# A change to a kernel

A Trainium2 kernel in Tile. Each change is traced through the code before it is run; then its result is given, and at the end why.

## The inputs

From the reference program:

~~~python
D_MODEL = 1024
BATCH = 1
SEQ = 256
DEPTH = 2
CHUNK = 64
N_MIXERS = 2
N_CONV_LAYERS = (DEPTH + 1) // 2
N_MLA_LAYERS = DEPTH // 2
D_FF = 2816
FFN_RES_WEIGHT = 0.5
CONV_WIDTH = 31
N_HEADS = 8
QK_NOPE = 128
QK_ROPE = 64
V_HEAD = 128
Q_LORA = 512
KV_LORA = 256
ROPE_THETA = 10000.0
Q_BLOCK = 128
RMS_EPS = 1e-6
POS_OFFSET_MAX = 65536
DEPTH_2 = 1
HEAD_DIM = 64
A_Q_HEADS = 8
A_KV_HEADS = 2
A_GROUP = A_Q_HEADS // A_KV_HEADS
WINDOW = 128
BLOCK = 128
B_HEADS = 4
B_VDIM = 2 * HEAD_DIM
A_WIDTH = A_Q_HEADS * HEAD_DIM
B_WIDTH = B_HEADS * B_VDIM
D_FF_2 = 256 * ((8 * D_MODEL // 3 + 255) // 256)
EPS = 1e-6
N_MOD = 9
NEG = -1e30
SPLIT_SIZES = (
    A_Q_HEADS * HEAD_DIM,
    A_KV_HEADS * HEAD_DIM,
    A_KV_HEADS * HEAD_DIM,
    B_HEADS * 2 * HEAD_DIM,
    B_HEADS * 2 * HEAD_DIM,
    B_HEADS * B_VDIM,
    D_MODEL,
    D_MODEL,
)
IN_COLS = sum(SPLIT_SIZES)
SPLIT_POINTS = tuple(int(v) for v in np.cumsum(SPLIT_SIZES)[:-1])
def setup_inputs(seed=0):
    out = dict(first_inputs(seed))
    for name, value in second_inputs(seed + 1).items():
        if name != "x":
            out[name + "_2"] = value
    return out
def setup_inputs(seed=0):
    import zlib
    import numpy as np
    out = dict(_drawn_inputs(seed))
    spreads = {}
    factors = {'ffn_norm1': 4.725,
     'mix_norm': 4.169,
     'ffn_norm2': 5.732,
     'conv_norm': 3.846,
     'mla_q_norm': 8.0,
     'mla_kv_norm': 8.0,
     'final_norm': 2.741,
     'b_mod_2': 3.325,
     'norm_ffn1_2': 8.0,
     'norm_mix_2': 8.0,
     'qn_a_2': 22.528,
     'kn_a_2': 22.292,
     'sink_a_2': 8.0,
     'qn_b_2': 8.0,
     'kn_b_2': 8.0,
     'lam_q1_2': 64.0,
     'lam_k1_2': 64.0,
     'lam_q2_2': 8.0,
     'lam_k2_2': 8.0,
     'subln_b_2': 64.0,
     'norm_ffn2_2': 24.612}
    for name, (base, spread) in spreads.items():
        noise = np.random.default_rng([zlib.crc32(name.encode()), seed]).standard_normal(out[name].shape)
        drawn = base * np.exp(spread * noise) if base else spread * noise
        out[name] = __import__('jax').numpy.asarray(drawn.astype(out[name].dtype))
    for name, factor in factors.items():
        out[name] = (out[name] * factor).astype(out[name].dtype)
    return out
~~~

## The kernel

This version passes the check below. Parts that the changes do not touch are left out, as marked.

~~~python
from contextlib import ExitStack, contextmanager
import numpy as np
import concourse.bass as bass
import concourse.tile as tile
from concourse import mybir
from concourse.masks import make_identity
from concourse._compat import with_exitstack
F32 = mybir.dt.float32
F32R = mybir.dt.float32r
BF16 = mybir.dt.bfloat16
I32 = mybir.dt.int32
AF = mybir.ActivationFunctionType
ALU = mybir.AluOpType
AX = mybir.AxisListType
PSUM = bass.MemoryType.PSUM
P = 128
S = 256
D = 1024
NF = 11
UN = 2048
KW = 31
EPS = 1e-6
LAM0 = 0.8 - 0.6 * 1.0
NEG = -1e30
R_RAW, R_HI, R_LO, R_W2 = 4, 16, 16, 8
class Build:
    def __init__(self, ctx, tc, a):
        self.tc, self.nc, self.a = tc, tc.nc, a
        pool = lambda name, **kw: ctx.enter_context(tc.tile_pool(name=name, bufs=1, **kw))
        self.sb = pool("sb")
        self.ps = pool("ps", space=PSUM)
        self.pinned = False
        self.last = None
        self.n = 0
        self.gtag = "wk"
        self.flip = 0
    def t(self, shape, dt=F32, tag=None, bufs=1, pool=None):
        self.n += 1
        return (pool or self.sb).tile(shape, dt, tag=tag, bufs=bufs, name=f"{tag}_{self.n}")
    def bank(self, shape=(P, 512), tag="wk", dt=F32):
        return self.t(list(shape), dt, tag=tag, bufs=4, pool=self.ps)
    def small(self, w=1):
        return self.t([P, w], tag=f"sm{w}", bufs=8)
    def raw(self, src, w=UN, step=UN):
        r = self.t([P, UN], tag="raw", bufs=R_RAW)
        for i in range(0, w, step):
            s = slice(i, min(i + step, w))
            self.nc.sync.dma_start(out=r[:, s], in_=src[:, s])
        return r
    def unit(self, src, n=512, pool=None):
        r = self.raw(src, 4 * n)
        return [self.piece(r, i, n, pool) for i in range(4)]
    def piece(self, r, i, n=512, pool=None):
        hi = self.t([P, 512], F32R, tag="whi", bufs=R_W2 if pool else R_HI, pool=pool)
        lo = self.t([P, 512], F32R, tag="wlo", bufs=R_W2 if pool else R_LO, pool=pool)
        u = hi[:, :n], lo[:, :n]
        self.split(*u, r[:, i * n : i * n + n])
        return u
    def split(self, hi, lo, src, scale=None):
        nc = self.nc
        if scale is None:
            i = nc.scalar.copy(hi, src)
            j = nc.vector.tensor_tensor(out=lo, in0=src, in1=hi.bitcast(F32), op=ALU.subtract)
        else:
            i = nc.scalar.mul(hi, src, scale)
            j = nc.vector.scalar_tensor_tensor(
                out=lo, in0=src, scalar=scale, in1=hi.bitcast(F32), op0=ALU.mult, op1=ALU.subtract
            )
        self.last = i, j
    @contextmanager
    def in_turn(self):
        with ExitStack() as s:
            for i in self.last:
                s.enter_context(self.tc.issue_after(i.ins))
            yield
    def pin(self, i):
        return self.tc.keep_in_program_order(i) if self.pinned else i
    def matmul(self, *args, **kw):
        return self.pin(self.nc.tensor.matmul(*args, **kw))
    def transpose(self, out, src, ident):
        return self.pin(self.nc.tensor.transpose(out, src, ident))
    def mm3(self, out, a, b, start, stop):
        mm = self.matmul
        mm(out, a[0], b[0], start=start, stop=False)
        mm(out, a[0], b[1], start=False, stop=False)
        mm(out, a[1], b[0], start=False, stop=stop)
    def bcast(self, src, w, tag, bufs=1, pool=None):
        t = self.t([P, w], tag=tag, bufs=bufs, pool=pool)
        self.nc.sync.dma_start(out=t, in_=src.partition_broadcast(P))
        return t
    def rsqrt_mean(self, ssq, n, w=1):
        v = self.small(w)
        self.nc.vector.tensor_scalar(
            out=v, in0=ssq, scalar1=1.0 / n, scalar2=EPS, op0=ALU.mult, op1=ALU.add
        )
        return self.pow_half(v, w)
    def pow_half(self, v, w=1):
        r = self.small(w)
        self.nc.gpsimd.tensor_tensor(
            out=r, in0=v, in1=self.mhalf[:, :1].to_broadcast([P, w]), op=ALU.pow
        )
        return r
    def sum_squares(self, src, n, scale=1.0):
        ssq = self.small()
        junk = self.t([P, 512], tag="junk").bitcast(BF16)
        self.nc.scalar.activation(junk[:, :n], src, AF.Square, scale=scale, accum_out=ssq)
        return ssq
    def rstd(self, src, n, scale=1.0):
        return self.rsqrt_mean(self.sum_squares(src, n, scale), n)
    def rstd_row(self, h):
        nc = self.nc
        a, b = (self.sum_squares(h[:, q * 512 : q * 512 + 512], 512) for q in range(2))
        v = self.small()
        nc.vector.tensor_scalar(
            out=v, in0=a, scalar1=1.0 / D, scalar2=EPS, op0=ALU.mult, op1=ALU.add
        )
        nc.vector.scalar_tensor_tensor(
            out=v, in0=b, scalar=1.0 / D, in1=v, op0=ALU.mult, op1=ALU.add
        )
        return self.pow_half(v)
    def transposed(self, src, nk, hi, lo):
        for k0 in range(0, nk, 4):
            m = min(4, nk - k0)
            pt = self.bank((P, 4, P))
            for k in range(m):
                self.transpose(
                    pt[:, k, :], src[:, (k0 + k) * P : (k0 + k + 1) * P], self.ident
                )
            self.split(hi[:, k0 : k0 + m, :], lo[:, k0 : k0 + m, :], pt[:, :m, :])
    def gained(self, src, x, gain, banks=2, tag="wk"):
        pt = [self.bank((P, 4, P), tag=tag) for _ in range(banks)]
        at = lambda k: pt[k % banks][:, k // banks, :]
        for k in range(8):
            self.transpose(at(k), src[:, k * P : k * P + P], self.ident)
        return [
            lambda k=k: self.split(x[0][:, k, :], x[1][:, k, :], at(k), gain[:, k : k + 1])
            for k in range(8)
        ]
    def xpair(self, t):
        return (
            self.t([P, 8, P], F32R, tag=f"xh{t}"),
            self.t([P, 8, P], F32R, tag=f"xl{t}"),
        )
    def turn_in(self, t, y, gain=None):
        def post():
            self.x[t] = x = self.xpair(t)
            if gain is None:
                return self.transposed(y, 8, *x)
            for split in self.gained(y, x, gain):
                split()
        return post
    def flush(self):
        for post in self.pending:
            post()
        self.pending = []
    def prep(self, t, gain):
        self.rs[t] = self.rstd_row(self.h[t])
        return self.turn_in(t, self.h[t], gain)
    def start(self, units, gain):
        nc, x = self.nc, self.a["x"]
        dma = nc.sync.dma_start
        raw, pieces = [], [[], []]
# ... lines 163 to 168 left out
        self.x = [self.xpair(t) for t in range(2)]
        def split(*steps):
            for f in steps:
                with self.in_turn() if self.last else ExitStack():
                    f()
        def piece(i):
            return lambda: pieces[i].append(self.piece(raw[i], len(pieces[i])))
# ... lines 176 to 181 left out
        ps = [self.cols(0, pieces, 512, ks=range(4))]
# ... lines 183 to 185 left out
        ps.append(self.cols(1, pieces, 512, ks=range(4)))
# ... lines 187 to 191 left out
    def warm_pe(self, n):
        ps = self.bank()
        for _ in range(n):
            self.matmul(ps, self.zeros[:, :P], self.zeros, start=True, stop=True)
    def scaled(self, y, src, scale):
        for q in range(2):
            s = slice(q * 512, q * 512 + 512)
            self.nc.vector.tensor_mul(y[:, s], src[:, s], scale[:, s])
    def shifted(self, y, r, shift):
        for q in range(2):
            s = slice(q * 512, q * 512 + 512)
            self.nc.vector.scalar_tensor_tensor(
                out=y[:, s], in0=y[:, s], scalar=r[:, :1], in1=shift[:, s],
                op0=ALU.mult, op1=ALU.add,
            )
    def prep_mod(self, t, scale, shift):
        y = self.t([P, D], tag="y", bufs=2)
        r = self.rstd_row(self.h[t])
        self.scaled(y, self.h[t], scale)
        self.shifted(y, r, shift)
        self.rs[t] = None
        return self.turn_in(t, y)
    def between(self, t, scale, shift):
        nc = self.nc
        y = self.t([P, D], tag="y", bufs=2)
# ... lines 217 to 235 left out
    def cols(self, t, units, n, ps=None, ks=range(8)):
        if ps is None:
            ps = self.bank(tag=self.gtag)
        for k in ks:
            a = tuple(x[:, k, :] for x in self.x[t])
            self.mm3(ps[:, :n], a, units[k // 4][k % 4], k == 0, k == 7)
        return ps
    def rows(self, acc, a, unit, start, stop):
        for nh in range(2):
            for kk in range(2):
                self.mm3(
                    acc[nh], tuple(x[:, kk, :] for x in a), unit[2 * kk + nh],
                    start and kk == 0, stop and kk == 1,
                )
    def ffn(self, w, finish, after, mid=None, slow=False, begun=None):
        nc, tc = self.nc, self.tc
        with tc.tile_pool(name=f"ffn{self.n}", bufs=1) as fp:
# ... lines 253 to 256 left out
            def up(j):
                u[j] = [self.unit(w[3 * j + i]) for i in range(2)]
            def down_in(j):
                w2[j] = self.unit(w[3 * j + 2], pool=fp)
            def load(j):
                up(j)
                down_in(j)
            def gate(j, t, ps):
                sc = 1.0 if self.rs[t] is None else self.rs[t][:, :1]
                sg = self.t([P, 256], tag="sg", bufs=2, pool=fp)
                nc.scalar.activation(sg, ps[:, :256], AF.Silu, scale=sc)
                g[j, t] = self.t([P, 256], tag="gg", bufs=3, pool=fp)
                nc.vector.scalar_tensor_tensor(
                    out=g[j, t], in0=ps[:, 256:], scalar=sc, in1=sg, op0=ALU.mult, op1=ALU.mult
                )
            def gu(j, t):
                gate(j, t, self.cols(t, u[j], 512))
            def turn(j, t):
                hi = self.t([P, 2, P], F32R, tag=f"gh{t}", bufs=2, pool=fp)
                lo = self.t([P, 2, P], F32R, tag=f"gl{t}", bufs=2, pool=fp)
                self.transposed(g[j, t], 2, hi, lo)
                g[j, t] = hi, lo
            def down(j, t):
                self.rows(acc[t], g[j, t], w2[j], j == 0, j == NF - 1)
# ... lines 281 to 334 left out
            if slow:
                post()
    def out_rows(self, x, units, finish, after, mid=None):
        acc, done, post = {}, [0, 0], []
        def step(order):
            for c in order:
                if c in "pm":
                    (post[0] if c == "p" else mid)()
                    continue
                t = int(c)
                if t not in acc:
                    acc[t] = [self.bank(tag="acc") for _ in range(2)]
                i = done[t]
                z = tuple(v[:, 2 * i : 2 * i + 2] for v in x[t])
                self.rows(acc[t], z, units[i], i == 0, i == 3)
                done[t] += 1
                if i == 3:
                    finish(t, acc[t])
                    (self.pending if t else post).append(after(t))
        return step
    def add_whole(self, t, acc):
        for nh in range(2):
            s = slice(nh * 512, nh * 512 + 512)
            self.nc.vector.tensor_add(self.h[t][:, s], acc[nh], self.h[t][:, s])
    def add_half(self, t, acc):
        for nh in range(2):
            s = slice(nh * 512, nh * 512 + 512)
            self.nc.vector.scalar_tensor_tensor(
                out=self.h[t][:, s], in0=acc[nh], scalar=0.5, in1=self.h[t][:, s],
                op0=ALU.mult, op1=ALU.add,
            )
    def setup(self):
        nc, a = self.nc, self.a
        self.h = [self.t([P, D], tag=f"h{t}") for t in range(2)]
        self.x, self.rs, self.pending = {}, {}, []
        self.zeros = self.t([P, 1024], BF16, tag="y", bufs=2)[:, :512]
        nc.vector.memset(self.zeros, 0.0)
        self.ident = self.t([P, P], tag="ident")
        make_identity(nc, self.ident)
        self.mhalf = self.t([P, 1], tag="mhalf")
        nc.gpsimd.memset(self.mhalf, -0.5)
        self.warm(AF.Silu)
        ones = self.t([P, P], tag="ones")
        nc.gpsimd.memset(ones, 1.0)
        self.ones = ones
        self.onesr = self.t([P, P], F32R, tag="onesr")
        nc.vector.tensor_copy(self.onesr, ones)
        self.identb = self.t([P, P], BF16, tag="identb")
        nc.vector.tensor_copy(self.identb, self.ident)
    def warm(self, func):
        w = self.small()
        self.nc.scalar.activation(w, self.mhalf, func)
    def gain(self, name):
        g = self.t([P, 8], tag="gcol", bufs=2)
        self.nc.sync.dma_start(out=g, in_=self.a[name])
        return g
    def copy(self, out, src):
        self.flip ^= 1
        if self.flip:
            self.nc.scalar.copy(out, src)
        else:
            self.nc.vector.tensor_copy(out, src)
    def rotary(self):
        nc, a = self.nc, self.a
        pos_i = self.t([P, 4], I32, tag="pos_i")
        for i, name in enumerate(("positions", "positions_2")):
            nc.sync.dma_start(
                out=pos_i[:, 2 * i : 2 * i + 2], in_=a[name][0].rearrange("(t p) -> p t", p=P)
            )
# ... lines 404 to 406 left out
        with self.tc.tile_pool(name="rot", bufs=1) as rp:
# ... lines 408 to 415 left out
            nc.vector.tensor_scalar(
                out=k, in0=ang, scalar1=0.15915494309189535, scalar2=big, op0=ALU.mult, op1=ALU.add
            )
            nc.vector.tensor_scalar(out=k, in0=k, scalar1=big, scalar2=None, op0=ALU.subtract)
            c1, c2 = 6.28125, 253.0 / 131072.0
            c3 = 6.283185307179586 - c1 - c2
            src = ang
            for c in (c1, c2, c3):
                nc.vector.scalar_tensor_tensor(
                    out=r, in0=k, scalar=-c, in1=src, op0=ALU.mult, op1=ALU.add
                )
                src = r
            lim = 3.1415925
            nc.vector.tensor_scalar(
                out=r, in0=r, scalar1=lim, scalar2=-lim, op0=ALU.min, op1=ALU.max
            )
            self.sin = self.t([P, 2, 2, 32], tag="sin")
            self.cos = self.t([P, 2, 2, 32], tag="cos")
            nc.scalar.activation(self.sin.rearrange("p a b c -> p (a b c)"), r, AF.Sin)
            nc.vector.scalar_tensor_tensor(
                out=k, in0=r, scalar=-1.0, in1=r, op0=ALU.mult, op1=ALU.max
            )
            nc.vector.tensor_scalar(
                out=k, in0=k, scalar1=-1.0, scalar2=1.5707963267948966, op0=ALU.mult, op1=ALU.add
            )
            nc.scalar.activation(self.cos.rearrange("p a b c -> p (a b c)"), k, AF.Sin)
    def conv(self, after):
        nc, tc, a = self.nc, self.tc, self.a
        with tc.tile_pool(name="conv", bufs=1) as cp:
            T = lambda shape, tag, dt=F32, bufs=1: self.t(shape, dt, tag=tag, bufs=bufs, pool=cp)
            wdw = T([P, 8, KW], "wdw")
            nc.sync.dma_start(out=wdw, in_=a["dw"])
            gch = T([P, 8], "gch")
            nc.sync.dma_start(out=gch, in_=a["conv_g"])
            pad = KW - 1
            ut = T([P, 8, pad + S], "ut")
            nc.gpsimd.memset(ut[:, :, :pad], 0.0)
            vt = T([P, 8, S], "vt")
            def taps_pe(c):
                ps = self.bank()
                for k in range(KW):
                    dg = T([P, P], "dg", bufs=4)
                    nc.scalar.activation(dg, self.ident, AF.Copy, scale=wdw[:, c, k : k + 1])
                    self.matmul(
                        ps[:, :S], dg, ut[:, c, k : k + S], start=k == 0, stop=k == KW - 1
                    )
                nc.scalar.copy(vt[:, c, :], ps[:, :S])
            def taps_dve(cs):
                for k in range(KW):
                    for c in cs:
                        v, src, w = vt[:, c, :], ut[:, c, k : k + S], wdw[:, c, k : k + 1]
                        if k == 0:
                            nc.scalar.activation(v, src, AF.Copy, scale=w)
                        else:
                            nc.vector.scalar_tensor_tensor(
                                out=v, in0=src, scalar=w, in1=v, op0=ALU.mult, op1=ALU.add
                            )
            us, un, half = {}, {}, {}
            def load(j):
                un[j] = [self.unit(a["pw1"][2 * j + i]) for i in range(2)]
            def glu(j, t):
                ps = self.cols(t, un[j], 512)
                if t not in half:
                    half[t] = self.small()
                    nc.vector.tensor_scalar(
                        out=half[t], in0=self.rs[t], scalar1=0.5, scalar2=None, op0=ALU.mult
                    )
                r = half[t][:, :1]
                sg = T([P, 256], "sg", bufs=2)
                nc.scalar.activation(sg, ps[:, 256:], AF.Tanh, scale=r)
                us[j, t] = T([P, 256], "u", bufs=4)
                nc.scalar.mul(us[j, t], ps[:, :256], r)
                nc.vector.scalar_tensor_tensor(
                    out=us[j, t], in0=sg, scalar=1.0, in1=us[j, t], op0=ALU.add, op1=ALU.mult
                )
            def turn(j, t):
                pt = self.bank((P, 4, P))
                for c in range(2):
                    self.transpose(pt[:, c, :], us[j, t][:, c * P : c * P + P], self.ident)
                nc.scalar.copy(
                    ut[:, 2 * j : 2 * j + 2, pad + t * P : pad + t * P + P], pt[:, :2, :]
                )
            load(0)
            load(1)
            glu(0, 0)
            glu(1, 0)
            self.flush()
            turn(0, 0)
            glu(0, 1)
            turn(1, 0)
            glu(1, 1)
            turn(0, 1)
            for j in (2, 3):
                load(j)
                glu(j, 0)
                turn(j - 1, 1)
                glu(j, 1)
                turn(j, 0)
            ssq = [self.bank(tag="acc") for _ in range(2)]
            ms = T([P, 2], "ms")
            squared = []
            def squares(c):
                sq = T([P, S], "sq", bufs=4)
                nc.scalar.activation(sq, vt[:, c, :], AF.Square)
                squared.append(c)
                for t in range(2):
                    self.matmul(
                        ssq[t][:, :1], sq[:, t * P : t * P + P], self.ones[:, :1],
                        start=len(squared) == 1, stop=len(squared) == 8,
                    )
            taps_pe(3)
            turn(3, 1)
            taps_pe(5)
            taps_dve((0, 1))
            for c in (0, 1, 3):
                squares(c)
            taps_pe(7)
            taps_dve((2, 4, 6))
            for c in (5, 2, 4, 6, 7):
                squares(c)
            uw = [self.unit(a["pw2"][0])]
            rb = T([P, S], "rb")
            prb = self.bank()
            for t in range(2):
                nc.vector.tensor_scalar(
                    out=ms[:, t : t + 1], in0=ssq[t][:, :1], scalar1=1.0 / D, scalar2=EPS,
                    op0=ALU.mult, op1=ALU.add,
                )
            r = self.pow_half(ms, 2)
            for t in range(2):
                rr = T([P, P], "rr", bufs=2)
                nc.vector.tensor_scalar(
                    out=rr, in0=self.ones, scalar1=r[:, t : t + 1], scalar2=None, op0=ALU.mult
                )
                self.matmul(
                    prb[:, t * P : t * P + P], rr, self.ident, start=True, stop=True
                )
            nc.vector.tensor_copy(rb, prb[:, :S])
            zh, zl = T([P, 8, S], "zh", F32R), T([P, 8, S], "zl", F32R)
            zs = [[z[:, :, t * P : t * P + P] for z in (zh, zl)] for t in range(2)]
            for c in range(8):
                z = T([P, S], "z", bufs=3)
                nc.vector.tensor_mul(z, vt[:, c, :], rb)
                nc.scalar.activation(z, z, AF.Silu, scale=gch[:, c : c + 1])
                self.split(zh[:, c, :], zl[:, c, :], z)
                if c == 1:
                    spread = self.last[1]
            with self.tc.issue_after(spread.ins):
                uw += [self.unit(a["pw2"][i]) for i in range(1, 4)]
            self.out_rows(zs, uw, self.add_whole, after)("0101001p1")
    def rope(self, out, x, cc, ss, heads, tmp):
        nc = self.nc
        v = lambda ap: ap.rearrange("p (h f d) -> p h f d", h=heads, f=2)
        bc = lambda tab, i: tab[:, i : i + 1, :].to_broadcast([P, heads, 32])
        for i in range(2):
            nc.vector.tensor_tensor(
                out=v(out)[:, :, i, :], in0=v(x)[:, :, i, :], in1=bc(cc, i), op=ALU.mult
            )
            nc.vector.tensor_tensor(
                out=v(tmp)[:, :, i, :], in0=v(x)[:, :, 1 - i, :], in1=bc(ss, i), op=ALU.mult
            )
        nc.vector.tensor_add(out, out, tmp)
    def to_heads(self, dst, src, t, m):
        pt = self.bank((P, 4, P))
        for i in range(m):
            self.transpose(pt[:, i, :], src[:, i * P : i * P + P], self.ident)
        self.copy(dst[:, :m, t * P : t * P + P], pt[:, :m, :])
    def mla(self, after):
        nc, tc, a = self.nc, self.tc, self.a
        mm = self.matmul
        scale = float((128 + 64) ** -0.5)
        with tc.tile_pool(name="mla", bufs=1) as mp:
            T = lambda shape, tag, dt=F32, bufs=1: self.t(shape, dt, tag=tag, bufs=bufs, pool=mp)
            gq = self.bcast(a["mla_q_norm"][0], 512, "gq", pool=mp)
            gkv = self.bcast(a["mla_kv_norm"][0], 256, "gkv", pool=mp)
            neg = T([1, 64], "neg", BF16)
            nc.gpsimd.memset(neg, NEG)
            early = T([1, P], "early", BF16)
            nc.gpsimd.memset(early[:, :64], 1.0)
            nc.gpsimd.memset(early[:, 64:], 0.0)
            ss = T([P, 2, 2, 32], "ss")
            cc = T([P, 2, 2, 32], "cc")
# ... lines 598 to 608 left out
            self.gtag = "acc"
            ua = [self.unit(a["wa"][i]) for i in range(2)]
            ub = [self.unit(a["wa"][2 + i], 320) for i in range(2)]
            uq = self.unit(a["wq_rope"][0])
            uv = self.unit(a["wkv"][1])
            def latent(t, src, g, n, dst):
                r = self.rs[t][:, :1]
                both = self.small()
                nc.vector.tensor_mul(both, self.rstd(src, n, scale=r), r)
                c = self.t([P, D], tag="y", bufs=2)
                nc.vector.scalar_tensor_tensor(
                    out=c[:, :n], in0=src, scalar=both[:, :1], in1=g, op0=ALU.mult, op1=ALU.mult
                )
                s = slice(t * P, t * P + P)
                return lambda: self.transposed(
                    c[:, :n], n // P, dst[0][:, :, s], dst[1][:, :, s]
                )
            def in_q(t):
                return latent(t, self.cols(t, ua, 512)[:, :512], gq, 512, cq)
            def in_kv(t):
                pb = self.cols(t, ub, 320)
                turn = latent(t, pb[:, :256], gkv, 256, ckv)
                kx = T([P, 64], "kx")
                nc.scalar.mul(kx, pb[:, 256:320], self.rs[t][:, :1])
# ... lines 633 to 636 left out
                def post():
                    turn()
                    self.to_heads(krt, kr, t, 1)
                return post
            def q_rope(t):
                ps = self.bank(tag="acc")
                for k in range(4):
                    self.mm3(
                        ps, tuple(x[:, k, t * P : t * P + P] for x in cq), uq[k], k == 0, k == 3
                    )
                qr = self.t([P, D], tag="y", bufs=2)[:, :512]
                tmp = self.t([P, 512], tag="junk")
                self.rope(qr, ps, cc[:, t], ss[:, t], 8, tmp)
                return lambda: self.to_heads(qrt, qr, t, 4)
            v = [T([P, D], f"v{t}") for t in range(2)]
            def values_in(t):
                for nh in range(2):
                    ps = self.bank(tag="acc")
                    for k in range(2):
                        self.mm3(
                            ps, tuple(x[:, k, t * P : t * P + P] for x in ckv),
                            uv[2 * k + nh], k == 0, k == 1,
                        )
                    self.copy(v[t][:, nh * 512 : nh * 512 + 512], ps)
            def head_t(dst, hd, piece, nk, x):
                ps = self.bank((P, 2, S), tag="acc")
                o = hd % 4 * P
                for k in range(nk):
                    self.mm3(
                        ps[:, 0, :], tuple(w[:, o : o + P] for w in piece(k)),
                        tuple(c[:, k, :] for c in x), k == 0, k == nk - 1,
                    )
                self.copy(dst[:, hd, :], ps[:, 0, :])
# ... lines 670 to 693 left out
            def query(hd):
                head_t(qnt, hd, lambda k: un[hd // 4][k], 4, cq)
            def softmax(hd):
# ... lines 697 to 731 left out
                pr[hd] = p
            def turn(hd):
                pt = self.bank((P, 4, P))
                for i in range(3):
                    self.transpose(pt[:, i, :], pr[hd][:, i * P : i * P + P], self.ident)
                pts[hd] = T([P, 3, P], "pT", bufs=2)
                self.copy(pts[hd], pt[:, :3, :])
            def values(hd):
                po = self.bank(tag="acc" if hd < 4 else "wk")
                hs = slice(hd * P, hd * P + P)
                mm(po[:, :S], v[0][:, hs], pts[hd][:, :2, :], start=True, stop=False)
                mm(po[:, P:S], v[1][:, hs], pts[hd][:, 2, :], start=False, stop=True)
                for t in range(2):
                    s = slice(t * P, t * P + P)
                    self.split(xs[t][0][:, hd, :], xs[t][1][:, hd, :], po[:, s])
# ... lines 747 to 771 left out
    def mod_setup(self, ctx):
        nc, a = self.nc, self.a
        c = self.t([P, 8], tag="c")
        nc.sync.dma_start(out=c, in_=a["c"])
        self.cact = self.t([P, 8], tag="cact")
        nc.scalar.activation(self.cact, c, AF.Silu)
        dram = ctx.enter_context(
            self.tc.tile_pool(name="mods", bufs=1, space=bass.MemoryType.DRAM)
        )
        self.mods = [dram.tile([1, 512], F32, name=f"mod{i}") for i in range(18)]
# ... lines 782 to 784 left out
        acc = self.t([P, 512], tag="macc", pool=self.fp)
# ... lines 786 to 801 left out
        ps = self.bank()
        self.matmul(ps, self.onesr, hi, start=True, stop=False)
        self.matmul(ps, self.onesr, lo, start=False, stop=True)
# ... lines 805 to 820 left out
    def mod_load(self, part, which):
        v = self.t([P, D], tag=("msh", "msc", "gain")[which], pool=(self.mp, self.mp, self.sb)[which])
        for half in range(2):
            self.nc.sync.dma_start(
                out=v[:, half * 512 : half * 512 + 512],
                in_=self.mods[6 * part + 2 * which + half][0].partition_broadcast(P),
            )
        return v
    def add_gated(self, t, acc, out=None):
        nc = self.nc
        for nh in range(2):
            s = slice(nh * 512, nh * 512 + 512)
            y = self.t([P, D], tag="y", bufs=2)[:, :512]
            nc.vector.tensor_mul(y, acc[nh], self.gate[:, s])
            nc.vector.tensor_add(self.h[t][:, s], self.h[t][:, s], y)
            if out is not None:
                nc.sync.dma_start(out=out[t * P : t * P + P, s], in_=self.h[t][:, s])
    def mix_setup(self):
        nc, a = self.nc, self.a
        T = lambda shape, tag, dt=F32, bufs=1: self.t(shape, dt, tag=tag, bufs=bufs, pool=self.mp)
# ... lines 841 to 880 left out
    def mix(self, after):
        nc, tc, a = self.nc, self.tc, self.a
        mm = self.matmul
        with tc.tile_pool(name="mix", bufs=1) as mp:
            T = lambda shape, tag, dt=F32, bufs=1: self.t(shape, dt, tag=tag, bufs=bufs, pool=mp)
# ... lines 886 to 907 left out
            def rotated(src, w, heads, name, t, dst):
                cc, ss = tabs[name]
                y = self.t([P, D], tag="y", bufs=2)
                self.rope(y[:, :w], src, cc[:, t], ss[:, t], heads, y[:, 512 : 512 + w])
                return lambda: self.to_heads(dst, y[:, :w], t, w // P)
            def normed_keys(src, w, heads, name, t, dst):
                r = inverse_rms(src, w, heads)
                xn = T([P, 2 * 2 * S], "pb", bufs=2)
                nc.vector.tensor_tensor(
                    out=xn[:, :w].rearrange("p (h d) -> p h d", h=heads),
                    in0=src.rearrange("p (h d) -> p h d", h=heads),
                    in1=r.unsqueeze(2).to_broadcast([P, heads, 64]), op=ALU.mult,
                )
                return rotated(xn[:, :w], w, heads, name, t, dst)
            def normed_queries(src, name, t, dst, rq):
                post = rotated(src, 512, 8, name, t, dst)
                nc.vector.tensor_copy(rq[:, t], inverse_rms(src, 512, 8, True))
                return post
# ... lines 926 to 930 left out
            def win(i, w=512):
                return [self.unit(a["win"][2 * i + k], w) for k in range(2)]
            units = {}
            def load(i, w=512):
                units[i] = win(i, w)
            rqa, rqb = (T([P, 2, 8], n) for n in ("rqa", "rqb"))
            def queries(i, name, dst, rq, t):
                return normed_queries(self.cols(t, units[i], 512), name, t, dst, rq)
            def keys_b(t):
                return normed_keys(self.cols(t, units[1], 512), 512, 8, "kn_b_2", t, kb)
            def values_b(t):
                self.copy(vb[t], self.cols(t, units[2], 512))
            def keys_a(t):
                ps = self.cols(t, units[4], 256)
                self.copy(va[t], ps[:, P : 2 * P])
                return normed_keys(ps[:, :P], P, 2, "kn_a_2", t, ka)
            sig = [T([P, 2 * D], f"sig{t}") for t in range(2)]
            def gates(i, t):
                ps = self.cols(t, units[5 + i], 512)
                nc.scalar.activation(sig[t][:, i * 512 : i * 512 + 512], ps, AF.Tanh, scale=0.5)
# ... lines 951 to 968 left out
            def exps(ps, nm, rq):
                p = T([P, 2, 2, S], "pb", bufs=2)
                sums = self.small(4)
                for i in range(2):
                    for t in range(2):
                        j = slice(2 * i + t, 2 * i + t + 1)
                        nc.scalar.activation(
                            p[:, i, t, :], ps[i][:, t, :], AF.Exp, bias=nm[:, j],
                            scale=rq[:, t, i : i + 1], accum_out=sums[:, j],
                        )
                return p, sums
            def by_head(mx):
                return mx.rearrange("p (i t) -> p i t", i=2)
            def turned(p):
                pt = self.bank((P, 2, 2, P))
                for t in range(2):
                    for kt in range(2):
                        self.transpose(
                            pt[:, kt, t, :], p[:, t, kt * P : kt * P + P], self.ident
                        )
                at = T([P, 2, 2, P], "pt", bufs=3)
                self.copy(at, pt)
                return at
# ... lines 992 to 1014 left out
            def turn_b(hd):
                pr["b", hd] = turned(pr["b", hd][:, 0])
            def out_b(hd):
                at = pr["b", hd]
                po = self.bank((P, 2, 2, P), tag="acc")
                for t in range(2):
                    for kt in range(2):
                        mm(po[:, 0, t, :], at[:, kt, t, :], vb[kt][:, hd * P : hd * P + P],
                           start=kt == 0, stop=kt == 1)
                self.copy(qb[:, hd].rearrange("p (t d) -> p t d", t=2), po[:, 0])
# ... lines 1025 to 1046 left out
            def turn_a(j):
                pr["a", j] = [turned(pr["a", j][:, i]) for i in range(2)]
            def out_a(j):
                po = self.bank(tag="acc")
                for i in range(2):
                    at = pr["a", j][i]
                    for kt in range(2):
                        mm(po[64 * i : 64 * i + 64, :S], va[kt][:, 64 * i : 64 * i + 64],
                           at[:, kt], start=kt == 0, stop=kt == 1)
                self.copy(qa[:, j], po[:, :S])
# ... lines 1057 to 1072 left out
            def branch(br, t, units):
                acc = [self.bank(tag="acc") for _ in range(2)]
                for i in range(2):
                    z = tuple(x[:, 4 * br + 2 * i : 4 * br + 2 * i + 2] for x in xs[t])
                    self.rows(acc, z, units[i], i == 0, i == 1)
                for nh in range(2):
                    s = slice(br * D + nh * 512, br * D + nh * 512 + 512)
                    nc.vector.scalar_tensor_tensor(
                        out=sig[t][:, s], in0=sig[t][:, s], scalar=1.0, in1=acc[nh],
                        op0=ALU.add, op1=ALU.mult,
                    )
            def branch_in(br):
                return [self.unit(a["wbr"][2 * br + i]) for i in range(2)]
            def split_a(t):
                self.split(xs[t][0][:, :4], xs[t][1][:, :4], qa[:, :, t * P : t * P + P])
            def merge(t):
                nc.vector.tensor_add(sig[t][:, :D], sig[t][:, :D], sig[t][:, D:])
                return lambda: self.transposed(sig[t][:, :D], 8, *m[t])
# ... lines 1091 to 1168 left out
            branch(0, 1, ubr[0])
            m[1] = self.xpair(1)
            mg1_turn = merge(1)
            self.gtag = "wk"
            self.out_rows(m, uw, self.add_gated, after, mg1_turn)("00m00111p1")
@with_exitstack
def tile_kernel(ctx, tc, a, out):
    b = Build(ctx, tc, a)
    nc = tc.nc
    b.setup()
    def then(gain):
        return lambda t: b.prep(t, gain)
    def mods(first, count, then=None):
        def mid(j):
            if j == 3 and then:
                then()
            if j % 2 == 0 and j // 2 <= count:
                b.mod_group(first + j // 2 - 1)
        return mid
    def modulated(part):
        shift, scale = b.mod_load(part, 0), b.mod_load(part, 1)
        return lambda t: b.prep_mod(t, scale, shift)
    g = b.gain("ffn_norm1_0")
    begun = b.start([a["f0"][i] for i in range(2)], g)
    with b.in_turn():
        b.mod_setup(ctx)
    g = b.gain("mix_norm_0")
    b.ffn(a["f0"], b.add_half, then(g), mods(0, 4, b.rotary), begun=begun)
    g = b.gain("ffn_norm2_0")
    b.conv(then(g))
    g = b.gain("ffn_norm1_1")
    b.ffn(a["f1"], b.add_half, then(g), mods(4, 4))
# ... lines 1201 to 1205 left out
    b.mp = ctx.enter_context(tc.tile_pool(name="mod", bufs=1))
    shift, scale = b.mod_load(0, 0), b.mod_load(0, 1)
    b.ffn(a["f3"], b.add_half, lambda t: b.between(t, scale, shift), mods(12, 3), slow=True)
    b.gate = b.mod_load(0, 2)
    b.mix_setup()
    b.ffn(a["f4"], b.add_gated, modulated(1), mods(15, 3), slow=True)
    b.gate = b.mod_load(1, 2)
    b.mix(modulated(2))
    b.gate = b.mod_load(2, 2)
    b.ffn(a["f5"], lambda t, acc: b.add_gated(t, acc, out[0]), lambda t: lambda: None)
def pack_gu(w1, w3):
    u = [w.reshape(2, 4, P, NF, 256) for w in (w1, w3)]
    return np.stack(u, axis=4).transpose(3, 0, 2, 1, 4, 5).reshape(NF, 2, P, UN)
def pack_rows(w):
    k = w.shape[0] // 256
    return w.reshape(k, 2, P, D).transpose(0, 2, 1, 3).reshape(k, P, UN)
def pack_cols(w, n=512):
    k, c = w.shape[0] // 512, w.shape[1] // n
    u = w.reshape(k, 4, P, c, n).transpose(3, 0, 2, 1, 4).reshape(c * k, P, 4 * n)
    return np.pad(u, ((0, 0), (0, 0), (0, UN - 4 * n)))
def pack_ffn(w1, w3, w2):
    return np.concatenate([pack_gu(w1, w3), pack_rows(w2)[:, None]], axis=1).reshape(
        3 * NF, P, UN
    )
def pack(i):
    o = {}
    for n in (
        "x", "positions", "positions_2", "mla_q_norm", "mla_kv_norm", "final_norm", "b_mod_2", "norm_ffn1_2", "norm_mix_2", "norm_ffn2_2",
        "qn_a_2", "kn_a_2", "qn_b_2", "kn_b_2", "lam_q1_2", "lam_k1_2", "lam_q2_2", "lam_k2_2",
        "subln_b_2",
    ):
        o[n] = np.asarray(i[n])
    i = {k: np.asarray(v) for k, v in i.items()}
    for n in ("ffn_norm1", "mix_norm", "ffn_norm2"):
        for l in range(2):
            o[f"{n}_{l}"] = i[n][l].reshape(8, P).T
    f = [(i[f"ffn{m}_w1"][l], i[f"ffn{m}_w3"][l], i[f"ffn{m}_w2"][l])
         for l in range(2) for m in (1, 2)]
    for m in (1, 2):
        w = i[f"w_ffn{m}_in_2"][0]
        f.append((w[:, : NF * 256], w[:, NF * 256 :], i[f"w_ffn{m}_out_2"][0]))
    for n, w in enumerate(f):
        o[f"f{n}"] = pack_ffn(*w)
    w = i["conv_w_pw1"][0].reshape(D, 2, 4, 256).transpose(0, 2, 1, 3).reshape(D, 2 * D)
    o["pw1"] = pack_cols(w)
    o["pw2"] = pack_rows(i["conv_w_pw2"][0])
    o["dw"] = i["conv_w_dw"][0].reshape(KW, 8, P).transpose(2, 1, 0)
    o["conv_g"] = i["conv_norm"][0].reshape(8, P).T
    w = i["mla_w_a"][0]
    o["wa"] = np.concatenate([pack_cols(w[:, :512]), pack_cols(w[:, 512:], 320)])
    w = i["mla_w_uq"][0]
    o["wq_nope"] = pack_cols(w[:, :, :128].reshape(512, D))
    o["wq_rope"] = pack_cols(w[:, :, 128:].reshape(512, 512))
    w = i["mla_w_ukv"][0]
    o["wkv"] = np.concatenate(
        [pack_rows(w[:, :, :128].reshape(256, D)), pack_rows(w[:, :, 128:].reshape(256, D))]
    )
    o["wo"] = pack_rows(i["mla_w_o"][0])
    o["c"] = i["c_2"][0].reshape(8, P).T
    w = i["w_mod_2"][0]
    o["wmod"] = pack_cols(w)
    w = i["w_in_2"][0]
    qa, ka, va, qb, kb, vb, ga, gb = np.split(w, [512, 640, 768, 1280, 1792, 2304, 3328], axis=1)
    qa = qa.reshape(D, 2, 4, 64).transpose(0, 2, 1, 3).reshape(D, 512)
    o["win"] = np.concatenate(
        [pack_cols(x) for x in (qb, kb, vb, qa)]
        + [pack_cols(np.concatenate([ka, va], axis=1), 256)]
        + [pack_cols(x) for x in (ga, gb)]
    )
    o["sink"] = i["sink_a_2"][0].reshape(2, 4).T.reshape(8).repeat(2)
    wa = i["w_branch_a_2"][0].reshape(2, 4, 64, D).transpose(1, 0, 2, 3).reshape(512, D)
    o["wbr"] = np.concatenate([pack_rows(wa), pack_rows(i["w_branch_b_2"][0])])
    o["wout"] = pack_rows(i["w_out_2"][0])
    o["inv_freq"] = (10000.0 ** (-np.arange(32) / 32.0)).astype(np.float32)
    return {k: np.ascontiguousarray(v) for k, v in o.items()}
def kernel(**inputs):
    import concourse.bacc as bacc
    from concourse.bass_utils import run_bass_kernel_spmd
    nc = bacc.Bacc("TRN2", target_bir_lowering=False, num_devices=1)
    arrays, a = {}, {}
    for name, value in pack(inputs).items():
        arrays[f"in_{name}_dram"] = value
        a[name] = nc.dram_tensor(
            f"in_{name}_dram", value.shape, mybir.dt.from_np(value.dtype), kind="ExternalInput"
        ).ap()
    out = nc.dram_tensor("out_0_dram", (1, S, D), F32, kind="ExternalOutput").ap()
    with tile.TileContext(nc) as tc:
        tile_kernel(tc, a, out)
    r = run_bass_kernel_spmd(nc, [arrays], core_ids=[0])
    return r.results[0]["out_0_dram"]
~~~

## The check

Each version is built for the chip and then run in the instruction-level simulator with its race detector on. The run must end, and the outputs must be finite and agree with the reference within bounds. A version can fail by a data race, a semaphore race, a deadlock, NaN or inf, wrong values, a read of memory that it has not written, or a refusal by the build. The simulator fills memory that was never written with NaN and refuses most reads of bytes that still belong to an earlier tile. Tile gives a tile its slot at its first write; tiles of one tag take their slots in the order in which the code first writes them, while other ready work may be reordered; a deadlock over slots is found when the kernel is built. The race detector takes semaphore waits and drains, with what follows from them, as order. Queue order serves between TensorE's matmuls and transposes, except in the row-tile case below; on another engine it does not order a compute instruction's write after an earlier compute instruction's read, whatever the distance. It also counts as data races, when nothing orders them, two engines on one PSUM bank and 32-partition quadrant, reads included; two matmuls from different row tiles of one tiling mode into one bank and quadrant; and two Pool instructions in which different Q7 cores both read or both write the same 16 partitions, the cores being counted from each operand's start partition. A wait on an engine's compute instruction covers its earlier compute instructions. Most reads of SBUF or PSUM bytes last written under another tensor's name are refused, padding included.

## Change 1, to the kernel above

~~~diff
--- before.py
+++ after.py
@@ -441,35 +441,71 @@
             nc.scalar.activation(self.cos.rearrange("p a b c -> p (a b c)"), k, AF.Sin)
     def conv(self, after):
         nc, tc, a = self.nc, self.tc, self.a
-        with tc.tile_pool(name="conv", bufs=1) as cp:
+        with ExitStack() as ctx:
+            cp = ctx.enter_context(tc.tile_pool(name="conv", bufs=1))
             T = lambda shape, tag, dt=F32, bufs=1: self.t(shape, dt, tag=tag, bufs=bufs, pool=cp)
-            wdw = T([P, 8, KW], "wdw")
-            nc.sync.dma_start(out=wdw, in_=a["dw"])
+            wdw = T([P, KW], "wdw")
+            nc.sync.dma_start(out=wdw, in_=a["dw0"])
             gch = T([P, 8], "gch")
             nc.sync.dma_start(out=gch, in_=a["conv_g"])
-            pad = KW - 1
-            ut = T([P, 8, pad + S], "ut")
-            nc.gpsimd.memset(ut[:, :, :pad], 0.0)
-            vt = T([P, 8, S], "vt")
-            def taps_pe(c):
+            ut = T([P, 8, KW + S], "ut")
+            nc.gpsimd.memset(ut[:, :, :KW], 0.0)
+            vt = [
+                self.t([P, D], tag="y", bufs=2).rearrange("p (c n) -> p c n", c=8)
+                for _ in range(2)
+            ]
+            v0 = T([P, S], "v0")
+            dram = ctx.enter_context(
+                tc.tile_pool(name="convd", bufs=1, space=bass.MemoryType.DRAM)
+            )
+            span = P + KW
+            dg, uq = {}, {}
+            def diagonals(c):
+                dg[c] = T([P, 8, 4, 32], f"dg{c}")
+                nc.sync.dma_start(
+                    out=dg[c].rearrange("p s j i -> p (s j i)"), in_=a["dg"][c - 1]
+                )
+            def ship(j, t):
+                d = dram.tile([P, 2, span], F32, name=f"shift{j}{t}")
+                nc.sync.dma_start(out=d, in_=ut[:, 2 * j : 2 * j + 2, t * P : t * P + span])
+                u = T([P, 2, 4, span - 3], "shifted", bufs=3)
+                for r in range(4):
+                    for c in range(2):
+                        nc.sync.dma_start(
+                            out=u[32 * r : 32 * r + 32, c],
+                            in_=d[:, c, r : r + span - 3].rearrange("(g i) m -> i g m", g=4),
+                        )
+                uq[j, t] = u
+            def taps_pe(c, t):
                 ps = self.bank()
+                u = uq[c // 2, t]
+                for s in range(8):
+                    for g in range(4):
+                        self.matmul(
+                            ps[32 * g : 32 * g + 32, :P], dg[c][:, s, g, :],
+                            u[:, c % 2, g, 4 * s : 4 * s + P], start=s == 0, stop=s == 7,
+                        )
+                nc.vector.tensor_copy(vt[t][:, c, :], ps[:, :P])
+                squares(c, t, ps[:, :P])
+            def taps_dve():
                 for k in range(KW):
-                    dg = T([P, P], "dg", bufs=4)
-                    nc.scalar.activation(dg, self.ident, AF.Copy, scale=wdw[:, c, k : k + 1])
-                    self.matmul(
-                        ps[:, :S], dg, ut[:, c, k : k + S], start=k == 0, stop=k == KW - 1
-                    )
-                nc.scalar.copy(vt[:, c, :], ps[:, :S])
-            def taps_dve(cs):
-                for k in range(KW):
-                    for c in cs:
-                        v, src, w = vt[:, c, :], ut[:, c, k : k + S], wdw[:, c, k : k + 1]
-                        if k == 0:
-                            nc.scalar.activation(v, src, AF.Copy, scale=w)
-                        else:
-                            nc.vector.scalar_tensor_tensor(
-                                out=v, in0=src, scalar=w, in1=v, op0=ALU.mult, op1=ALU.add
-                            )
+                    src, w = ut[:, 0, k + 1 : k + 1 + S], wdw[:, k : k + 1]
+                    if k == 0:
+                        nc.scalar.activation(v0, src, AF.Copy, scale=w)
+                    else:
+                        nc.vector.scalar_tensor_tensor(
+                            out=v0, in0=src, scalar=w, in1=v0, op0=ALU.mult, op1=ALU.add
+                        )
+                for t in range(2):
+                    v = v0[:, t * P : t * P + P]
+                    nc.scalar.copy(vt[t][:, 0, :], v)
+            total = {}
+            def squares(c, t, src):
+                sq = T([P, P], f"sq{t}", bufs=3)
+                nc.scalar.activation(sq, src, AF.Square)
+                if t in total:
+                    nc.vector.tensor_add(sq, sq, total[t])
+                total[t] = sq
             us, un, half = {}, {}, {}
             def load(j):
                 un[j] = [self.unit(a["pw1"][2 * j + i]) for i in range(2)]
@@ -493,8 +529,9 @@
                 for c in range(2):
                     self.transpose(pt[:, c, :], us[j, t][:, c * P : c * P + P], self.ident)
                 nc.scalar.copy(
-                    ut[:, 2 * j : 2 * j + 2, pad + t * P : pad + t * P + P], pt[:, :2, :]
-                )
+                    ut[:, 2 * j : 2 * j + 2, KW + t * P : KW + t * P + P], pt[:, :2, :]
+                )
+                ship(j, t)
             load(0)
             load(1)
             glu(0, 0)
@@ -508,61 +545,61 @@
             for j in (2, 3):
                 load(j)
                 glu(j, 0)
+                if j == 2:
+                    for c in range(1, 8):
+                        diagonals(c)
                 turn(j - 1, 1)
                 glu(j, 1)
                 turn(j, 0)
-            ssq = [self.bank(tag="acc") for _ in range(2)]
-            ms = T([P, 2], "ms")
-            squared = []
-            def squares(c):
-                sq = T([P, S], "sq", bufs=4)
-                nc.scalar.activation(sq, vt[:, c, :], AF.Square)
-                squared.append(c)
-                for t in range(2):
-                    self.matmul(
-                        ssq[t][:, :1], sq[:, t * P : t * P + P], self.ones[:, :1],
-                        start=len(squared) == 1, stop=len(squared) == 8,
-                    )
-            taps_pe(3)
-            turn(3, 1)
-            taps_pe(5)
-            taps_dve((0, 1))
-            for c in (0, 1, 3):
-                squares(c)
-            taps_pe(7)
-            taps_dve((2, 4, 6))
-            for c in (5, 2, 4, 6, 7):
-                squares(c)
-            uw = [self.unit(a["pw2"][0])]
-            rb = T([P, S], "rb")
-            prb = self.bank()
-            for t in range(2):
-                nc.vector.tensor_scalar(
-                    out=ms[:, t : t + 1], in0=ssq[t][:, :1], scalar1=1.0 / D, scalar2=EPS,
-                    op0=ALU.mult, op1=ALU.add,
-                )
-            r = self.pow_half(ms, 2)
-            for t in range(2):
+            r, zs = {}, {}
+            def inverse(t):
+                ps = self.bank(tag="acc")
+                self.matmul(ps[:, :1], total[t], self.ones[:, :1], start=True, stop=True)
+                r[t] = self.rsqrt_mean(ps[:, :1], D)
+            def normed(t):
                 rr = T([P, P], "rr", bufs=2)
                 nc.vector.tensor_scalar(
-                    out=rr, in0=self.ones, scalar1=r[:, t : t + 1], scalar2=None, op0=ALU.mult
-                )
-                self.matmul(
-                    prb[:, t * P : t * P + P], rr, self.ident, start=True, stop=True
-                )
-            nc.vector.tensor_copy(rb, prb[:, :S])
-            zh, zl = T([P, 8, S], "zh", F32R), T([P, 8, S], "zl", F32R)
-            zs = [[z[:, :, t * P : t * P + P] for z in (zh, zl)] for t in range(2)]
-            for c in range(8):
-                z = T([P, S], "z", bufs=3)
-                nc.vector.tensor_mul(z, vt[:, c, :], rb)
-                nc.scalar.activation(z, z, AF.Silu, scale=gch[:, c : c + 1])
-                self.split(zh[:, c, :], zl[:, c, :], z)
-                if c == 1:
-                    spread = self.last[1]
-            with self.tc.issue_after(spread.ins):
-                uw += [self.unit(a["pw2"][i]) for i in range(1, 4)]
-            self.out_rows(zs, uw, self.add_whole, after)("0101001p1")
+                    out=rr, in0=self.ones, scalar1=r[t][:, :1], scalar2=None, op0=ALU.mult
+                )
+                prb = self.bank(tag="acc")[:, :P]
+                self.matmul(prb, rr, self.ident, start=True, stop=True)
+                zs[t] = self.xpair(t)
+                for c0, c1 in ((0, 2), (2, 4), (4, 8)):
+                    n = c1 - c0
+                    z = T([P, 4, P], "z", bufs=2)[:, :n]
+                    nc.vector.tensor_tensor(
+                        out=z, in0=vt[t][:, c0:c1, :],
+                        in1=prb.unsqueeze(1).to_broadcast([P, n, P]), op=ALU.mult,
+                    )
+                    for c in range(c0, c1):
+                        nc.scalar.activation(
+                            z[:, c - c0, :], z[:, c - c0, :], AF.Silu, scale=gch[:, c : c + 1]
+                        )
+                    self.split(zs[t][0][:, c0:c1, :], zs[t][1][:, c0:c1, :], z)
+            taps_pe(1, 0)
+            taps_pe(2, 0)
+            turn(3, 1)
+            taps_dve()
+            uw = [self.unit(a["pw2"][i]) for i in range(2)]
+            for c in range(3, 8):
+                taps_pe(c, 0)
+            squares(0, 0, v0[:, :P])
+            taps_pe(1, 1)
+            taps_pe(2, 1)
+            inverse(0)
+            taps_pe(3, 1)
+            taps_pe(4, 1)
+            normed(0)
+            uw += [self.unit(a["pw2"][i]) for i in range(2, 4)]
+            for c in range(5, 8):
+                taps_pe(c, 1)
+            squares(0, 1, v0[:, P:])
+            step = self.out_rows(zs, uw, self.add_whole, after)
+            step("0")
+            inverse(1)
+            step("0")
+            normed(1)
+            step("0011p11")
     def rope(self, out, x, cc, ss, heads, tmp):
         nc = self.nc
         v = lambda ap: ap.rearrange("p (h f d) -> p h f d", h=heads, f=2)
@@ -1249,7 +1286,13 @@
     w = i["conv_w_pw1"][0].reshape(D, 2, 4, 256).transpose(0, 2, 1, 3).reshape(D, 2 * D)
     o["pw1"] = pack_cols(w)
     o["pw2"] = pack_rows(i["conv_w_pw2"][0])
-    o["dw"] = i["conv_w_dw"][0].reshape(KW, 8, P).transpose(2, 1, 0)
+    w = i["conv_w_dw"][0]
+    o["dw0"] = w[:, :P].T
+    w = np.pad(w, ((1, 0), (0, 0))).reshape(8, 4, 8, 4, 32).transpose(2, 1, 4, 0, 3)[1:]
+    dg = np.zeros((7, 4, 32, 8, 4, 32), np.float32)
+    for k in range(32):
+        dg[:, :, k, :, :, k] = w[:, :, k]
+    o["dg"] = dg.reshape(7, P, 1024)
     o["conv_g"] = i["conv_norm"][0].reshape(8, P).T
     w = i["mla_w_a"][0]
     o["wa"] = np.concatenate([pack_cols(w[:, :512]), pack_cols(w[:, 512:], 320)])
~~~

### Trace

1. Hunks in order.
- Pools: `conv` opens pool "conv" plus a DRAM pool "convd". `wdw` shrinks to [P, 31]. `ut` becomes [P, 8, 287] with a zero head of 31. `vt` becomes two tiles of tag "y" (bufs 2), and `v0` is new.
- `diagonals` loads `dg1`..`dg7`, 4096 B each per partition.
- `ship` stores a slice of `ut` to DRAM and reads it back into tag "shifted", bufs 3.
- `taps_pe(c, t)` uses one "wk" bank and 32 matmuls with 32-column outputs. `taps_dve` handles only channel block 0. `squares` accumulates in tags "sq0" and "sq1".
- `turn` writes at offset 31 and calls `ship`. The j loop calls `diagonals`.
- The tail is replaced by `inverse`, `normed`, a new tap order and pieces of `out_rows`.
- `pack`: "dw" is replaced by "dw0" and "dg".

2. Are the tap indices right? The old read was `k + n` with pad 30; the new one is `k + 1 + n` with pad 31, which is the same element. For the PE, weights are padded by one leading zero row, so padded tap 4s+r reads element 4s+r+n. `u[32r+i, c, g, m]` is `d[32g+i, c, r+m]`, and the matmul reads m = 4s+n. The product is w[4s+r] times d[32g+i, 4s+r+n], nonzero only where i equals the weight's column. First trip s=0: m 0..127. Middle trip s=4: 16..143. Last trip s=7: 28..155, inside span-3 = 156. For r=3, 3+156 = 159 = span. For t=1 the slice of `ut` is 128..286 of 287. All in range.

3. Does `pack` agree? The padded [32, 1024] is reshaped to (s, r, c, g, i), transposed to (c, r, i, s, g), and block 0 is dropped. `dg[:, :, k, :, :, k] = w[:, :, k]` has shape (7,4,8,4) on both sides. The partition is 32r+i and the free index is 128s+32g+j, as in tile [P, 8, 4, 32]. Consistent.

4. Do four outputs in one bank collide? Each output is 32 partitions, at 0, 32, 64 and 96, with K = 128, so there is one row tile. The Trainium skill on PSUM says the clearing by a first matmul covers bank times written quadrants and that groups in different quadrants are independent. `start=s == 0` therefore clears only its own quadrant.

5. `nc.vector.tensor_copy(vt[t][:, c, :], ps[:, :P])` and the ScalarE Square both read that bank. Tile serializes two engines on one bank of a tensor. Closed.

6. Is `vt` wholly written before `normed`? Block 0 comes from `taps_dve` and blocks 1..7 from `taps_pe`, both placed before `normed(t)`. `total[0]` gets c = 1..7 and then 0; `total[1]` likewise, ahead of `inverse(1)`. No unwritten read appears.

7. `out_rows` gets "0", "0", then "0011p11": four of each t. `zs[1]` is set by `normed(1)` before the first "1". "acc" has 4 banks; two are held for t=0, and `inverse(1)` and `normed(1)` take the others and release them before acc[1] is written. That works.

8. Space. New conv pool: wdw 128 (padded), gch 32, ut 9184, v0 1024, dg 28672, shifted 3 × 4992 = 14976, sq 3072, rr 1024, z 4096, sg 2048, u 4096: 68352 B, against about 52 KB before. The visible tags of "sb" come to about 141000 B, but parts of the code are left out, so the full total cannot be formed. No refusal can be shown from it.

9. Does the rotation of "shifted" work? It has 3 slots, and `ship` runs in the order of `turn`. Order of turns: (0,0), (1,0), (0,1); for j=2: `turn(j - 1, 1)` = (1,1), then (2,0); for j=3: (2,1), then (3,0); last (3,1). So the tiles are first written in this order: #1 (0,0), #2 (1,0), #3 (0,1), #4 (1,1), #5 (2,0), #6 (2,1), #7 (3,0), #8 (3,1).

10. Who releases each? `taps_pe(c, t)` reads `uq[c // 2, t]`. Last readers: #1 by taps (1,0); #2 by (3,0); #5 by (5,0); #7 by (7,0); #3 by (1,1); #4 by (3,1); #6 by (5,1); #8 by (7,1). The code's order of taps is (1,0), (2,0), (3,0)..(7,0), then (1,1), (2,1) and on.

11. Slots by hand.
- Start: #1, #2 and #3 fill all three.
- taps (1,0) frees #1; #4 enters. Held: #2, #3, #4.
- taps (2,0) and (3,0) free #2; #5 enters. Held: #3, #4, #5.
- taps (4,0) and (5,0) free #5; #6 must enter before #7, being earlier in the tag. Held: #3, #4, #6, all for t=1.
- taps (6,0) reads `uq[3, 0]` = #7, which has no slot. It needs #3, #4 or #6 to be released, hence taps (1,1), (3,1) or (5,1).

12. Could the scheduler run taps (1,1) ahead of taps (6,0)? Its inputs are present: #3, `dg[1]` and `vt[1]`. But both begin with `ps = self.bank()`, tag "wk", and tiles of one tag are first written in code order. The bank of (6,0) must be first written before that of (7,0), and that before (1,1)'s. The first write of (6,0)'s bank is a matmul reading #7. Even with all four banks free, (1,1) may not take one first.

13. Is there an escape in the other order, #7 taking the freed slot before #6? Both are tag "shifted", and `ship(2, 1)` precedes `ship(3, 0)` in the code, so no. Could #3 be released by anything else? Its only readers are the matmuls of `taps_pe(1, 1)`, since block 0 goes through `taps_dve` from `ut`. The cycle is: the #7 load waits for the release of a t=1 tile, which waits for taps (1,1), which waits in "wk" order for taps (6,0), which waits for the #7 load. It closes.

14. Remaining places. `xpair(t)` in `normed` reuses xh/xl slots last read by `glu(3, t)`, earlier in code; the "p" post re-takes xh0 after the fourth "0". "y" gives two slots for two `vt` tiles; the other visible users within `conv` take none. "sq" rotates three slots with one predecessor live, which suffices.

15. Weighing: indices, weights, banks and writes before reads hold where printed. The slot cycle of steps 11 to 13 does not depend on timing; it follows from 3 slots, the order of ships and the order of taps. A cycle over slots is met at build, before any value exists. The forecast is that the build will report a deadlock, with the first wait at `taps_pe(6, 0)` for the "shifted" tile of (3, 0).

Verdict before the run: it deadlocks (chance of passing: 5 in 100).

### Result

The version deadlocked.

~~~text
DeadlockException: Deadlock detected!
Tile whi_769_3480 (needed by I-3482, InstTensorCopy from kernel.py::62) is waiting for a slot of tag 'whi' of pool 'sb' (bufs=16); all of that tag's slots are held by whi_662_2730, whi_664_2734, whi_666_2738, whi_668_2742, whi_671_2748, whi_673_2752, whi_675_2756, whi_677_2760, whi_709_3133, whi_711_3137, whi_713_3141, whi_715_3145, whi_718_3151, whi_720_3155, whi_722_3159, whi_724_3163.
Tile shifted_654_2598 (needed by I-2599, InstDMACopy from kernel.py::474) is waiting for a slot of tag 'shifted' of pool 'conv' (bufs=3); all of that tag's slots are held by shifted_591_2332, shifted_621_2427, shifted_649_2553.
Tile raw_804_3550 (needed by I-3551, InstDMACopy from kernel.py::48) is waiting for a slot of tag 'raw' of pool 'sb' (bufs=4); all of that tag's slots are held by raw_768_3478, raw_777_3496, raw_786_3514, raw_795_3532.
Tile gcol_1245_5309 (needed by I-5310, InstDMACopy from kernel.py::389) is waiting for a slot of tag 'gcol' of pool 'sb' (bufs=2); all of that tag's slots are held by gcol_525_2056, gcol_763_3469.
If the tiles on a line above must be live at the same time, raise bufs= for their tag or give some of them another tag.
  line 1335, in kernel: with tile.TileContext(nc) as tc:
~~~

## Trying a fix

Steps 11 to 13 found this. The blocked `shifted_654` is their #7, from `ship(3, 0)`; holders `shifted_591`, `shifted_621` and `shifted_649` are #3, #4 and #6. A repair must write `taps_pe(1, 1)`'s bank before `taps_pe(6, 0)`'s. Reordering adds no tile; a fourth slot adds 4992 B.

~~~diff
--- before.py
+++ after.py
@@ -582,8 +582,10 @@
             taps_dve()
             uw = [self.unit(a["pw2"][i]) for i in range(2)]
-            for c in range(3, 8):
+            for c in range(3, 6):
+                taps_pe(c, 0)
+            taps_pe(1, 1)
+            for c in range(6, 8):
                 taps_pe(c, 0)
             squares(0, 0, v0[:, :P])
-            taps_pe(1, 1)
             taps_pe(2, 1)
             inverse(0)
~~~

After `taps_pe(5, 0)` the holders are #3, #4 and #6. `taps_pe(1, 1)` needs only #3 and frees it for #7; `taps_pe(7, 0)` then frees #7 for #8, and every later tap finds its tile. Sums keep their order within each t. No space is added, but the enlarged conv pool may leave little room beside the unprinted tags, and races or wrong values could have been hidden behind the deadlock. The odds favour a pass. Chance of passing: 77 in 100.

The patched version passed the check.

The patched version passed in the simulator; it was not run on a chip. The patch cures the fault for the check: one tap of t=1 now precedes the last two of t=0, which gives up finishing the t=0 taps first. The cause's "must write `taps_pe(1, 1)`'s bank" first is too strong: by the slot count, a fourth slot also breaks the cycle, though no run tested it. The same tiles now fit, so the space risk did not come about.

## Why change 1 failed

The rule comes from the check: the first writes of one tag stay in code order, and a slot is taken at the first write; here each slot of "shifted" is freed after its tile's last reader. Two tags, "shifted" and "wk", each fixed an order, and with `bufs=3` the two could not both be kept.

Before the change the taps read `ut` directly. It held all of its channel blocks at once, so no tap's source waited for a rotating slot; the rotating `dg` tiles were written and read in the same order.

On a chip. The build stops while the instructions are being ordered, so no program exists and nothing reaches a chip.

The trace in hindsight. The forecast was right, and steps 9 to 13 decided it. Step 1 is false in "32 matmuls with 32-column outputs": each output is 32 partitions by 128 columns, and only the weight operand has 32 columns; step 4 used the right shape. Step 12 counts `vt[1]` among the inputs of taps (1,1); it is what they write, and the conclusion does not rest on it. Step 15 put the reported wait at `taps_pe(6, 0)`; the message names the waiting load, an InstDMACopy, that this matmul depends on. The space sums recount to 68352 and about 52 KB; step 8 rightly formed no full total. The build stopped first, so the failing version's values and races were never run. The patched version, with the same tiles and arithmetic, passed.

To carry over. When the tiles of a rotating tag are filled in one order and read in another, list them in first-write order beside the order of their last readers. If the tiles holding every slot all have their last read after the first read of one still waiting, and these reads make the first writes of tiles of another tag, which keep that order, the build deadlocks.
